# A change to a kernel

A Trainium2 kernel in raw Bass. Each change is traced through the code before it is run; then its result is given, and at the end why.

## The inputs

From the reference program:

~~~python
D_MODEL = 1024
BATCH = 1
SEQ = 512
DEPTH = 2
DEC_BATCH = 8
DEC_SEQ = 4
PAST_LEN = 2048
PAGE_SIZE = 128
N_MIXERS = 2
N_ATTN_LAYERS = (DEPTH + 1) // 2
N_CONV_LAYERS = DEPTH // 2
HEAD_DIM = 64
N_HEADS = D_MODEL // HEAD_DIM
N_KV_HEADS = 4
GQA_GROUP = N_HEADS // N_KV_HEADS
WINDOW = 128
BLOCK = WINDOW
WIN_BUF = min(WINDOW, PAST_LEN)
CONV_WIDTH = 31
D_CONV = D_MODEL
N_GROUPS = 4
EXPERTS_PER_GROUP = 8
N_EXPERTS = N_GROUPS * EXPERTS_PER_GROUP
TOP_K_IN_GROUP = 2
D_EXPERT = D_MODEL // 4
EPS = 1e-6
NEG_INF = -1e30
kernel_name = 'hybrid_swa_sink_conformer_hmoe_step'
_drawn_inputs = setup_inputs
def setup_inputs(seed: int = 0) -> dict:
    key = jax.random.key(seed)
    ks = jax.random.split(key, 32)
    f32 = jnp.float32
    def nrm(k, shape, scale):
        return jax.random.normal(k, shape, f32) * scale
    qkv_out = (N_HEADS + 2 * N_KV_HEADS) * HEAD_DIM
    return {
        'x_prompt': nrm(ks[0], (BATCH, SEQ, D_MODEL), 1.0),
        'x_sample': nrm(ks[1], (DEC_BATCH, DEC_SEQ, D_MODEL), 1.0),
        'cache_k': nrm(ks[2], (N_ATTN_LAYERS, DEC_BATCH, WIN_BUF, N_KV_HEADS, HEAD_DIM), 1.0),
        'cache_v': nrm(ks[3], (N_ATTN_LAYERS, DEC_BATCH, WIN_BUF, N_KV_HEADS, HEAD_DIM), 1.0),
        'state_conv': nrm(ks[4], (N_CONV_LAYERS, DEC_BATCH, CONV_WIDTH - 1, D_CONV), 1.0),
        'w_qkv': nrm(ks[5], (N_ATTN_LAYERS, D_MODEL, qkv_out), D_MODEL ** -0.5),
        'w_o': nrm(ks[6], (N_ATTN_LAYERS, N_HEADS * HEAD_DIM, D_MODEL), (N_HEADS * HEAD_DIM) ** -0.5),
        'attn_sinks': nrm(ks[7], (N_ATTN_LAYERS, N_HEADS), 0.5),
        'w_pw1': nrm(ks[8], (N_CONV_LAYERS, D_MODEL, 2 * D_CONV), D_MODEL ** -0.5),
        'b_pw1': nrm(ks[9], (N_CONV_LAYERS, 2 * D_CONV), 0.02),
        'w_dw': nrm(ks[10], (N_CONV_LAYERS, CONV_WIDTH, D_CONV), CONV_WIDTH ** -0.5),
        'b_dw': nrm(ks[11], (N_CONV_LAYERS, D_CONV), 0.02),
        'conv_ln_g': 1.0 + nrm(ks[12], (N_CONV_LAYERS, D_CONV), 0.02),
        'conv_ln_b': nrm(ks[13], (N_CONV_LAYERS, D_CONV), 0.02),
        'w_pw2': nrm(ks[14], (N_CONV_LAYERS, D_CONV, D_MODEL), D_CONV ** -0.5),
        'b_pw2': nrm(ks[15], (N_CONV_LAYERS, D_MODEL), 0.02),
        'norm_mix_g': 1.0 + nrm(ks[16], (DEPTH, D_MODEL), 0.02),
        'norm_ffn_g': 1.0 + nrm(ks[17], (DEPTH, D_MODEL), 0.02),
        'w_group_router': nrm(ks[18], (DEPTH, D_MODEL, N_GROUPS), D_MODEL ** -0.5),
        'b_group_router': nrm(ks[19], (DEPTH, N_GROUPS), 0.01),
        'w_expert_router': nrm(ks[20], (DEPTH, D_MODEL, N_EXPERTS), D_MODEL ** -0.5),
        'b_expert_router': nrm(ks[21], (DEPTH, N_EXPERTS), 0.01),
        'w_gate': nrm(ks[22], (DEPTH, N_EXPERTS, D_MODEL, D_EXPERT), D_MODEL ** -0.5),
        'w_up': nrm(ks[23], (DEPTH, N_EXPERTS, D_MODEL, D_EXPERT), D_MODEL ** -0.5),
        'w_down': nrm(ks[24], (DEPTH, N_EXPERTS, D_EXPERT, D_MODEL), D_EXPERT ** -0.5),
        'final_norm_g': 1.0 + nrm(ks[25], (D_MODEL,), 0.02),
    }
def setup_inputs(seed=0):
    import zlib
    import numpy as np
    out = dict(_drawn_inputs(seed))
    spreads = {}
    factors = {}
    for name, (base, spread) in spreads.items():
        noise = np.random.default_rng([zlib.crc32(name.encode()), seed]).standard_normal(out[name].shape)
        drawn = base * np.exp(spread * noise) if base else spread * noise
        out[name] = jnp.asarray(drawn.astype(out[name].dtype))
    for name, factor in factors.items():
        out[name] = (out[name] * factor).astype(out[name].dtype)
    return out
~~~

## The kernel

This version passes the check below. Parts that the changes do not touch are left out, as marked.

~~~python
from contextlib import ExitStack
import numpy as np
import concourse.bass as bass
from concourse import mybir
from concourse.alu_op_type import AluOpType as ALU
F32 = mybir.dt.float32
F32R = mybir.dt.float32r
I32 = mybir.dt.int32
U32 = mybir.dt.uint32
ACT = mybir.ActivationFunctionType
AX_X = mybir.AxisListType.X
ds = bass.ds
P = 128
D = 1024
KT = D // P
NP, NB, NQ = 512, 8, 4
NS = NB * NQ
T = NP + NS
TH = T // 2
NT = 5
H, HKV, DH = 16, 4, 64
G4 = H // HKV
WIN = 128
CW = 31
HIST = CW - 1
SEG = HIST + NQ
UW = HIST + NP + NB * SEG
# ... lines 28 to 40 left out
V_MIX, V_FFN, V_BA, V_BG, V_BDW, V_LNG, V_LNB, V_BPW2, V_DW = 0, 2, 4, 5, 6, 7, 8, 9, 10
NV = V_DW + CW
PE_TAPS = 3
ACT_TAPS = 8
END_TAPS = 10
assert ACT_TAPS % 4 == 0
def rows_of(t):
    return P if t < 4 else NS
class Steps:
    def __init__(self, eng, sem, start=0):
        self.eng, self.sem, self.start, self.n = eng, sem, start, 0
# ... lines 52 to 61 left out
def after(eng, sem, n):
    if not (isinstance(n, int) and n <= 0):
        eng.wait_ge(sem, n)
def settle(eng, sem):
    eng.sem_inc(sem, 1)
def hybrid_step(nc, x_prompt, x_sample, cache_k, cache_v, state_conv, w_qkv, w_o, attn_sinks,
# ... lines 68 to 72 left out
    def sb(name, shape, dt=F32):
        return ctx.enter_context(nc.sbuf_tensor(name, shape, dt))
    in_use = []
    def sem(name):
        in_use.append(nc.alloc_semaphore(name))
        return in_use[-1]
# ... lines 79 to 82 left out
    with ctx:
        ps = ctx.enter_context(nc.psum_tensor("ps", [P, 8, 512], F32))
        x_T = sb("x_T", [P, KT, T])
        at = {}
# ... lines 87 to 92 left out
        areaA = sb("areaA", [P, KT * T])
        at["B"] = nc.sbuf_base
        areaB = sb("areaB", [P, KT * UW])
# ... lines 96 to 99 left out
        ident = sb("ident", [P, P])
        ones = sb("ones", [P, P])
        before = sb("before", [P, P])
        slot_no = sb("slot_no", [P, CAP])
        chan = sb("chan", [P, KT, NV])
# ... lines 105 to 115 left out
        def halves(name, shape, area, first=0):
# ... lines 117 to 123 left out
        eps_col = small[:, 0:1]
# ... lines 125 to 130 left out
        NK = WIN + NS
# ... lines 132 to 135 left out
        half = lambda a: a.rearrange("p (c t) -> p c t", c=2)
# ... lines 137 to 146 left out
        def first_columns(sp, name, w, at):
            columns_landed[name] = [nc.alloc_semaphore(f"{name}_weights_landed{s}") for s in range(2)]
            for s in range(2):
                sp.dma_start(wring[:, s], columns(w, at[s])).then_inc(columns_landed[name][s], 16)
# ... lines 151 to 158 left out
        def load_down(sp, l, e, s):
            sp.dma_start(ring_down(s), rows_by_partition(w_down, l, e)).then_inc(down_landed[l][s], 16)
# ... lines 161 to 167 stand in the diff
            o_high = halves("o_high", [P, KT, T], "ring", 13888)
            o_low = halves("o_low", [P, KT, T], "S")
            w = w_halves_A
            junk = scratch[:, 12352:13376]
            sq = areaB[:, 0:2 * T].rearrange("p (b t) -> p b t", b=2)
# ... lines 173 to 186 left out
            s_probs = h_flat[:, NB * NK:2 * NB * NK].rearrange("p (b s) -> p b s", b=NB)
            s_p_T = h_flat[:, 2560:3584].rearrange("p (b r) -> p b r", b=NB)
# ... lines 189 to 199 left out
                                axis=1).astype(np.float32)
            pick_dram = nc.inline_tensor(pick, "head_pick").ap()
# ... lines 202 to 207 stand in the diff
            w_high = [sem(f"mix_w_high{s}") for s in range(2)]
            w_ready = [sem(f"mix_w_ready{s}") for s in range(2)]
# ... lines 210 to 212 left out
            squared, rooted, inverted, diag_ready = sem("mix_squared"), sem("mix_rooted"), sem("mix_inverted"), sem("mix_diag_ready")
# ... lines 214 to 219 left out
            scored, top_step, topped, exped = sem("scored"), sem("top_step"), sem("topped"), sem("exped")
            sunk, sunk_exped, totalled, norm_step, normed = sem("sunk"), sem("sunk_exped"), sem("totalled"), sem("norm_step"), sem("normed")
            inv_step = sem("inv_step")
            probs_turned, probs_kept, mixed = sem("probs_turned"), sem("probs_kept"), sem("mixed")
            o_high_done, o_ready = sem("o_high_done"), sem("o_ready")
            s_scored, s_step, s_shifted, s_exped = sem("sample_scored"), sem("sample_step"), sem("sample_shifted"), sem("sample_exped")
            s_turned, s_new_turned, s_kept, s_new_kept = sem("sample_turned"), sem("sample_new_turned"), sem("sample_kept"), sem("sample_new_kept")
            s_mixed, s_normed = sem("sample_mixed"), sem("sample_normed")
            s_o_turned, s_o_kept, s_o_high, s_o_ready = sem("sample_o_turned"), sem("sample_o_kept"), sem("sample_o_high"), sem("sample_o_ready")
            added = [sem(f"w_o_added{s}") for s in range(2)]
# ... lines 230 to 233 left out
            score_bank = lambda a, n: ps[:, 2 + a, (n % 2) * 256:(n % 2 + 1) * 256]
            turned_bank = lambda n: ps[:, 4 + n % 2, :].rearrange("p (a c q) -> p a c q", a=2, c=2)
# ... lines 236 to 242 stand in the diff
            landed_by = lambda i: 32 * min(i // 2 + 1, 5) + 64 * max(i // 2 - 4, 0)
            def load_weights(sp, i):
# ... lines 245 to 249 left out
                elif i < Q0:
                    src = columns(w_qkv[0], 1024 + i * P)
                    for a in range(2):
                        sp.dma_start(wring[:, s, 4 * a:4 * a + 4], src[:, 4 * a:4 * a + 4]).then_inc(w_landed[s], 16)
# ... lines 254 to 258 left out
            with nc.Block() as block:
                @block.sync
                def _(sp):
                    for t in range(NT):
                        src = x_prompt2[t * P:(t + 1) * P, :] if t < 4 else x_sample2
                        sp.dma_start(x_in[0:rows_of(t), t, :], src).then_inc(x_landed[t], 16)
# ... lines 265 to 276 left out
                    for new, old in ((k_sample, cache_k), (v_sample, cache_v)):
                        sp.dma_start(new[0, :, 0:WIN - NQ].rearrange("b s g d -> b s (g d)"),
                                     old[0, :, NQ:WIN].rearrange("b s g d -> b s (g d)")).then_inc(kv_stored, 16)
# ... lines 280 to 352 left out
                    a.wait()
# ... lines 354 to 363 stand in the diff
                        if t >= 3:
                            pe.wait_ge(x_kept, t - 2)
                        for k in range(KT):
                            mm = pe.transpose(ps[:, b + k // 4, (k % 4) * P:(k % 4) * P + r],
                                              x_in[0:r, t, k * P:(k + 1) * P], ident[0:r, 0:r])
                        mm.then_inc(x_turned, 1)
                    TERMS = ((0, x_high), (0, x_low), (1, x_high))
                    def project(i, bank, ks, cs=(0, 1)):
                        s = i % 2
                        for k in ks:
                            for which, x in TERMS:
                                for c in cs:
                                    mm = pe.matmul(ps[:, bank + c, 0:TH], w[:, s, which, k, :], x[:, k, c * TH:(c + 1) * TH],
                                                   start=(k == 0 and which == 0 and x is x_high), stop=(k == KT - 1 and which == 1))
                        return mm
                    pe.wait_ge(x_ready, 3)
# ... lines 380 to 385 stand in the diff
                    pe.wait_ge(w_ready[1], 1)
                    project(1, 0, range(KT)).then_inc(projected[1], 1)
                    pe.wait_ge(diag_ready, NT)
                    pe.wait_ge(vals_kept, 1)
# ... lines 390 to 428 left out
                    def score(j, hf):
# ... lines 430 to 434 left out
                        for n in (2 * hf, 2 * hf + 1):
                            for a in range(2):
                                lo = DH * a
# ... lines 438 to 440 left out
                    def turn(j, n):
                        pe.wait_ge(normed, 4 * j + n + 1)
                        after(pe, probs_kept, 4 * j + n - 1)
                        for a in range(2):
                            for c in halves_of(n):
                                mm = pe.transpose(turned_bank(n)[:, a, c, :], probs[:, j % 2, n, a, c * P:(c + 1) * P], ident[:, :])
                        mm.then_inc(probs_turned, 1)
                    def mix(j, n):
                        pe.wait_ge(probs_kept, 4 * j + n + 1)
                        if n == 0:
                            after(pe, o_ready, j)
                            if j == 0:
                                pe.wait_ge(sink_ready, 5)
                        for c in halves_of(n):
                            for a in range(2):
                                g = 2 * (j // 4) + a
                                mm = pe.matmul(ps[DH * a:DH * a + DH, 6, n * P:(n + 1) * P], v_rows[:, n - 1 + c, g * DH:(g + 1) * DH],
                                               p_T[:, (4 * j + n) % 3, a, c, :], start=(c == halves_of(n)[0]), stop=(c == 1))
                        mm.then_inc(mixed, 1)
                    def sample_scores():
                        pe.wait_ge(q_kept, 8)
                        pe.wait_ge(k_kept, 2)
                        for b in range(NB):
                            for new in range(2):
                                for g in range(HKV):
                                    lo, m = DH * (g % 2), g // 2
                                    q = s_q_new[lo:lo + DH, b].rearrange("p k t -> p (k t)")
                                    keys = k_T[lo:lo + DH, m, NP:T] if new else s_keys_T[lo:lo + DH, b, m, :]
                                    at = slice(WIN, NK) if new else slice(0, WIN)
# ... lines 470 to 481 stand in the diff
                    def sample_mix():
                        pe.wait_ge(s_kept, 1)
                        pe.wait_ge(s_new_kept, 1)
                        pe.wait_ge(vcache_landed, 16)
                        for new in range(2):
                            for b in range(NB):
                                for g in range(HKV):
                                    out = ps[32 * g:32 * g + 32, 7, b * DH:(b + 1) * DH]
                                    rows = s_pn_T[:, b, 32 * g:32 * g + 32] if new else s_p_T[:, b, 32 * g:32 * g + 32]
                                    vals = v_rows[0:NS, 4, g * DH:(g + 1) * DH] if new else s_val_rows[:, b, g * DH:(g + 1) * DH]
                                    mm = pe.matmul(out, rows, vals, start=(new == 0 and b == 0), stop=(new == 1 and b == NB - 1))
                        mm.then_inc(s_mixed, 1)
# ... lines 494 to 500 stand in the diff
                        nxt = Q0 + j + 1
                        score(j, 0)
                        if j >= 2:
                            mix(j - 2, 3)
# ... lines 505 to 513 left out
                        if j >= 1:
                            mix(j - 1, 0)
                            turn(j - 1, 2)
                        if j < 7:
                            project(nxt, 0, range(4, KT)).then_inc(projected[nxt % 2], 1)
                        if j >= 1:
# ... lines 520 to 558 stand in the diff
                        back(n, 1).then_inc(projected[n % 2], 1)
                    for n in range(2, KT):
                        back(n, 0)
                        back(n, 1).then_inc(projected[n % 2], 1)
# ... lines 563 to 565 left out
                @block.scalar
                def _(act):
# ... lines 568 to 574 stand in the diff
                        nc.scalar.activation(x_T[:, :, t * P:t * P + r],
                                             ps[:, b:b + 2, :].rearrange("p b (k t) -> p (b k) t", t=P)[:, :, 0:r],
                                             ACT.Copy).then_inc(x_kept, 1)
                    def x_highs(t):
                        r = rows_of(t)
                        act.wait_ge(x_gain_done, t + 1)
                        nc.scalar.activation(x_high[:, :, t * P:t * P + r], x_gained[:, t % 2, :, 0:r], ACT.Copy).then_inc(x_high_done, 1)
                    def high(i):
# ... lines 583 to 585 left out
                        nc.scalar.activation(w[:, s, 0], wring[:, s], ACT.Copy).then_inc(w_high[s], 1)
# ... lines 587 to 595 left out
                    nc.scalar.activation(v_halves[:, 0], w_v, ACT.Copy).then_inc(v_high, 1)
# ... lines 597 to 602 left out
                    nc.scalar.activation(rstd_cols, ssq, ACT.Sqrt, scale=1.0 / D, bias=eps_col).then_inc(rooted, 1)
                    act.wait_ge(spread, 1)
                    nc.scalar.activation(rstd_row[:, 0:NP], ps[:, 6, :], ACT.Copy).then_inc(rstd_kept, 1)
                    nc.scalar.activation(rstd_row[:, NP:T], ps[:, 7, 0:NS], ACT.Copy).then_inc(rstd_kept, 1)
                    for t in range(NT):
                        r = rows_of(t)
                        act.wait_ge(v_projected, t + 1)
                        nc.scalar.activation(v_rows[0:r, t, :], ps[0:r, 2 + t % 2, 0:256], ACT.Copy,
                                             scale=rstd_cols[0:r, t:t + 1]).then_inc(v_kept, 1)
# ... lines 612 to 615 left out
                    for r in range(4):
                        act.wait_ge(keys_turned, r + 1)
                        nc.scalar.activation(s_keys_T[:, 2 * r:2 * r + 2].rearrange("p b m s -> p (b m s)"), ps[:, 6 + r % 2, :],
                                             ACT.Copy).then_inc(keys_kept, 1)
                    def exps(j, hf):
                        act.wait_ge(topped, 2 * j + hf + 1)
# ... lines 622 to 629 left out
                    def sink_exps(j):
                        act.wait_ge(sunk, j + 1)
                        nc.scalar.activation(gap[:, j % 2], gap[:, j % 2], ACT.Exp, scale=0.125).then_inc(sunk_exped, 1)
                    def keep(j, n):
# ... lines 634 to 637 left out
                        nc.scalar.activation(p_T[:, i % 3, :, c:2, :], turned_bank(n)[:, :, c:2, :], ACT.Copy).then_inc(probs_kept, 1)
                    def keep_out_high(j):
                        act.wait_ge(mixed, 4 * j + 4)
                        nc.scalar.activation(o_high[:, j, 0:NP], ps[:, 6, :], ACT.Copy).then_inc(o_high_done, 1)
# ... lines 642 to 655 left out
                    for b in range(NB):
                        if b == 0:
                            act.wait_ge(s_shifted, 2)
                        nc.scalar.activation(s_probs[:, b, :], s_probs[:, b, :], ACT.Exp, scale=0.125, bias=s_nbias[:, b:b + 1],
                                             accum_out=s_total[:, b:b + 1]).then_inc(s_exped, 1)
                        if b in (2, 4):
                            keep(7, (b - 2) // 2)
# ... lines 663 to 686 stand in the diff
                        after(v, x_ready, t - 1)
                        v.tensor_tensor(x_gained[:, t % 2, :, 0:r], x_T[:, :, t * P:t * P + r],
                                        chan[:, :, V_MIX:V_MIX + 1].to_broadcast([P, KT, r]), ALU.mult).then_inc(x_gain_done, 1)
                    def x_lows(t):
                        r = rows_of(t)
                        v.wait_ge(x_high_done, t + 1)
                        at = slice(t * P, t * P + r)
# ... lines 694 to 700 left out
                    for t in range(1, NT):
                        gain(t)
                        x_lows(t - 1)
                        if t == 3:
# ... lines 705 to 710 stand in the diff
                    v.reciprocal(rstd_cols, rstd_cols).then_inc(inverted, 1)
                    v.wait_ge(inverted, 1)
                    for t in range(NT):
                        r = rows_of(t)
# ... lines 715 to 723 left out
                    def keep_q(j):
# ... lines 725 to 727 left out
                        v.tensor_tensor(half(q_T[:, j % 2, :]), ps[:, 0:2, 0:TH], half(rstd_row[:, :]), ALU.mult).then_inc(norm_step, 1)
                        v.wait_ge(norm_step, j + 1)
                        v.tensor_copy(s_q_new[:, :, j, :], q_T[:, j % 2, NP:T].rearrange("p (b t) -> p b t", b=NB)).then_inc(q_kept, 1)
                    def tops(j, hf):
# ... lines 732 to 745 left out
                        v.tensor_scalar(nbias[:, j % 2, c], top[:, j % 2, c], -0.125, None, ALU.mult).then_inc(topped, 1)
                    def sink_gap(j):
                        v.tensor_tensor(gap[:, j % 2], sinks[:, j, :], top[:, j % 2], ALU.subtract).then_inc(sunk, 1)
                    def normalise(j):
# ... lines 750 to 753 left out
                        v.reciprocal(inv[:, j % 2], total[:, j % 2]).then_inc(inv_step, 1)
# ... lines 755 to 760 left out
                    def keep_out_low(j):
                        v.wait_ge(o_high_done, j + 1)
                        v.tensor_tensor(o_low[:, j, 0:NP], ps[:, 6, :], o_high[:, j, 0:NP].bitcast(F32), ALU.subtract).then_inc(o_ready, 1)
# ... lines 764 to 774 left out
                    v.tensor_copy(ks_out, ps[0:NS, 7, 256:512]).then_inc(k_kept, 1)
# ... lines 776 to 791 left out
                    for b in range(0, NB, 3):
                        n = min(3, NB - b)
                        rows = ps[:, (0, 1, 7)[b // 3], 0:n * NK].rearrange("p (b s) -> p b s", s=NK)
                        s.done(v.tensor_tensor(s_probs[:, b:b + n, :], rows, s_bias[:, b:b + n, :], ALU.add))
                    s.wait()
                    s.link(v.tensor_reduce(s_top, s_probs, AX_X, ALU.max))
# ... lines 798 to 818 stand in the diff
                        v.tensor_copy(s_o[lo:lo + DH, 4 * m:4 * m + 4, :].rearrange("p i (b t) -> p i b t", t=NQ),
                                      rows.rearrange("p b (i t) -> p i b t", i=G4)).then_inc(s_o_kept, 1)
                    v.wait_ge(s_o_high, 1)
# ... lines 822 to 829 stand in the diff
                            v.wait_ge(route_landed[0], 64)
                            v.tensor_tensor(w_route[:, :, :], w_route[:, :, :], chan[:, :, V_FFN:V_FFN + 1].to_broadcast([P, KT, NR]),
                                            ALU.mult).then_inc(route_scaled[0], 1)
        std, rstd = areaS[:, 0:T], areaS[:, T:2 * T]
        def norm_stage(name, prefetch=None):
            sq = areaS[:, 2 * T:4 * T].rearrange("p (b t) -> p b t", b=2)
            squared, used, rooted = sem(name + "_squared"), sem(name + "_used"), sem(name + "_rooted")
            with nc.Block() as block:
# ... lines 838 to 842 left out
                def _(act):
                    for k in range(KT):
                        if k >= 2:
                            act.wait_ge(used, k - 1)
                        nc.scalar.activation(sq[:, k % 2, :], x_T[:, k, :], ACT.Square).then_inc(squared, 1)
                    act.wait_ge(used, KT)
                    nc.scalar.activation(half(std), ps[:, 0:2, 0:TH], ACT.Sqrt, scale=1.0 / D,
                                         bias=eps_col).then_inc(rooted, 1)
                    act.wait_ge(rooted, 1)
# ... lines 852 to 911 left out
        def project_back_stage(name, w, w_halves, operand, norm, offset, l, rows_stored, stores):
            sq = areaB[:, 0:2 * T].rearrange("p (b t) -> p b t", b=2)
# ... lines 914 to 916 left out
            added = [sem(f"{name}_added{s}") for s in range(2)]
            squared, summed = sem(f"{name}_squared"), sem(f"{name}_summed")
            inverted, scaled, out = sem(f"{name}_inverted"), sem(f"{name}_scaled"), sem(f"{name}_operand_ready")
            route_landed[l], route_scaled[l] = sem(f"route_weights_landed{l}"), sem(f"route_weights_scaled{l}")
            with nc.Block() as block:
# ... lines 922 to 940 left out
                def _(pe):
# ... lines 942 to 948 stand in the diff
                        cols.multiply(pe, s, 0, first=s == 0)
                    def turn(n):
                        for s in range(2):
                            pe.wait_ge(added[s], n)
                            cols.multiply(pe, s, n)
                            sums(2 * n + s - 2, s, isinstance(n, int) and n == 1 and s == 0, False)
# ... lines 955 to 960 left out
                def _(v):
                    if norm:
                        v.reciprocal(ln_std, ln_std).then_inc(inverted, 1)
                    if norm:
                        v.wait_ge(inverted, 1)
                    def scale(k):
                        v.tensor_tensor(operand[:, k, :], operand[:, k, :], ln_std, ALU.mult).then_inc(scaled, 1)
                    cols.x_lows(v, operand, scale if norm else None)
                    def add(n, last):
                        for s in range(2):
# ... lines 971 to 974 left out
                            v.scalar_tensor_tensor(xs, ps[:, 2 * s:2 * s + 2, 0:TH], off, xs,
                                                   ALU.add, ALU.add).then_inc(added[s], 1)
# ... lines 977 to 985 left out
                def _(act):
                    cols.high(act, 0, 0)
                    for k in range(KT):
                        if norm:
                            act.wait_ge(scaled, k + 1)
                            nc.scalar.activation(operand[:, k, :], operand[:, k, :], ACT.Silu,
                                                 scale=chan[:, k, V_LNG:V_LNG + 1], bias=chan[:, k, V_LNB:V_LNB + 1]).then_inc(out, 1)
# ... lines 993 to 995 left out
                    def square(n, first, last):
                        for s in range(2):
                            if not last:
                                cols.high(act, s, n + 1)
                            act.wait_ge(added[s], n + 1)
# ... lines 1001 to 1008 left out
        def conv_stage():
# ... lines 1010 to 1017 left out
            inverted, scaled = sem("mix1_inverted"), sem("mix1_scaled")
# ... lines 1019 to 1035 left out
            with nc.Block() as block:
# ... lines 1037 to 1046 left out
                def _(pe):
# ... lines 1048 to 1061 left out
                    def taps(k, b, early, final=False):
# ... lines 1063 to 1070 left out
                        if final:
                            pe.wait_ge(end_diag_ready, END_TAPS)
                            for j in range(END_TAPS):
                                at = CW - END_TAPS + j
# ... lines 1075 to 1231 left out
        def layernorm_stage():
# ... lines 1233 to 1239 left out
            sq = areaS[:, 2048:2048 + 2 * T].rearrange("p (b t) -> p b t", b=2)
            centred, squared, summed = sem("ln_centred"), sem("ln_squared"), sem("ln_summed")
            rooted = sem("ln_rooted")
            with nc.Block() as block:
# ... lines 1244 to 1274 left out
                def _(act):
                    for k in range(KT):
# ... lines 1277 to 1279 left out
                        nc.scalar.activation(sq[:, k % 2, :], c_T[:, k, :], ACT.Square).then_inc(squared, 1)
                    act.wait_ge(summed, KT)
                    nc.scalar.activation(half(ln_std), ps[:, 2:4, 0:TH], ACT.Sqrt, scale=1.0 / D, bias=eps_col).then_inc(rooted, 1)
                    act.wait_ge(rooted, 1)
# ... lines 1284 to 1302 left out
        final_gain, final_gain_landed = areaC[:, 3 * D:4 * D], nc.alloc_semaphore("final_gain_landed")
# ... lines 1304 to 1326 left out
        def table_matmuls(pe, match_ready, j, table_made, bank):
            for c in range(2 * NT):
                pe.wait_ge(match_ready, 2 * NT * j + c + 1)
                for a in range(2):
                    mm = pe.matmul(table(bank)[a * CAP:(a + 1) * CAP, :], match[:, c, :], tagged[c // NT][:, c % NT, :],
# ... lines 1332 to 1338 stand in the diff
            h_out = areaB[:, 2048:2048 + 3 * D].rearrange("p (b n) -> p b n", b=3)
            logits_T = areaB[:, 5120:5120 + T - 256]
            rooted, logits_T_done, logits_T_kept = sem(f"rooted{l}"), sem(f"logits_T_done{l}"), sem(f"logits_T_kept{l}")
            logits_done, turned = sem(f"logits_done{l}"), sem(f"x_turned{l}")
            filled, step, exped = sem(f"route_filled{l}"), sem(f"route_step{l}"), sem(f"route_exped{l}")
            dif_ready, choice_ready, ranked = sem(f"route_dif_ready{l}"), sem(f"choice_ready{l}"), sem(f"ranked{l}")
# ... lines 1345 to 1351 stand in the diff
                @block.sync
# ... lines 1353 to 1372 left out
                def _(pe):
                    pe.wait_ge(route_scaled[l], 1)
                    for k in range(KT):
                        for c in range(2):
# ... lines 1377 to 1391 stand in the diff
                            mm = pe.transpose(ps[0:r, b + k // 4, (k % 4) * P:(k % 4 + 1) * P],
                                              h_T[:, k, t * P:t * P + r], ident[:, :])
                        mm.then_inc(turned, 1)
                    pe.wait_ge(logits_T_kept, 2)
                    for t in range(NT):
                        r, lo, at = rows_of(t), 64 * (t // 2 > 0), (t - 2 * (t // 2 > 0)) * P
# ... lines 1398 to 1404 left out
                    for u in range(NT):
                        mm = pe.matmul(ps[:, 3, (u + 1) * NE:(NT + 1) * NE].rearrange("p (t e) -> p t e", e=NE), ones[:, :],
                                       taken[:, u:u + 1, :].to_broadcast([P, NT - u, NE]), start=False, stop=(u == NT - 1))
                    mm.then_inc(ranked, 1)
# ... lines 1409 to 1415 stand in the diff
                        if t >= 3:
                            act.wait_ge(h_stored[t % 3], 16)
                        by_part = ps[0:r, b:b + 2, :].rearrange("p c n -> p (c n)").rearrange("t (p k) -> t k p", k=KT)
                        nc.scalar.activation(h_out[0:r, t % 3, :].rearrange("t (k p) -> t k p", k=KT), by_part,
                                             ACT.Copy, scale=rstd[0:r, t:t + 1]).then_inc(h_scaled, 1)
# ... lines 1421 to 1427 stand in the diff
                    nc.scalar.activation(g_exp, g_exp, ACT.Exp).then_inc(exped, 1)
# ... lines 1429 to 1431 left out
                def _(v):
# ... lines 1433 to 1435 left out
                    for k in range(KT):
# ... lines 1437 to 1445 stand in the diff
                        r = rows_of(t)
                        s.done(v.scalar_tensor_tensor(logits[0:r, t, :], route_rows(t)[0:r, :], rstd[0:r, t:t + 1], b_rows[0:r, :],
# ... lines 1448 to 1632 left out
                    def turn(x):
                        pe.wait_ge(gathered[x.s], 16 * x.q + 16)
                        after(pe, turned_kept, x.e - 1)
                        turn_rows(pe, x.s, x.odd).then_inc(turned, 1)
# ... lines 1637 to 1834 left out
                        def mix(t):
                            r = rows_of(t)
                            v.wait_ge(first_scaled, t + 1)
                            v.scalar_tensor_tensor(x_rows[0:r, t, :], pairs[0:r, t, 1, :], weight[0:r, NT + t:NT + t + 1],
                                                   x_rows[0:r, t, :], ALU.mult, ALU.add).then_inc(mixed, 1)
# ... lines 1840 to 1949 left out
    for i, shape in enumerate(_OUTS):
# ... lines 1951 to 1954 left out
~~~

## The check

Each version is built for the chip and then run in the instruction-level simulator with its race detector on. The run must end, and the outputs must be finite and agree with the reference within bounds. A version can fail by a data race, a semaphore race, a deadlock, NaN or inf, wrong values, a read of memory that it has not written, or a refusal by the build. The simulator fills memory that was never written with NaN and refuses most reads of bytes that still belong to an earlier tile.

## Change 1, to the kernel above

~~~diff
--- before.py
+++ after.py
@@ -161,7 +161,7 @@
         w_q = w_qkv[0][:, 0:1024].rearrange("(k p) (m a i c) -> m a i p k c", p=P, m=2, a=2, i=G4)
         def attention_stage():
             x_in = areaS[:, :].rearrange("p (t d) -> p t d", t=NT)
-            vals = areaA[0:NV, 0:D]
+            vals = areaB[0:NV, 0:D]
             x_high = halves("mix_x_high", [P, KT, T], "h_T")
             x_low = halves("mix_x_low", [P, KT, T], "C")
             v_halves = halves("v_halves", [P, 2, KT, 256], "ring", 8256)
@@ -202,6 +202,7 @@
             row_dram = nc.inline_tensor(row_vals, "row_values").ap()
             x_landed = [sem(f"x_landed{t}") for t in range(NT)]
             vals_landed, const_step, vals_turned, vals_kept = sem("vals_landed"), sem("const_step"), sem("vals_turned"), sem("vals_kept")
+            gain_landed, gain_turned, gain_kept = sem("gain_landed"), sem("gain_turned"), sem("gain_kept")
             x_turned, x_kept, x_gain_done = sem("x_turned"), sem("x_kept"), sem("x_gain_done")
             x_high_done, x_ready = sem("x_high_done"), sem("x_ready")
             w_landed = [sem(f"mix_w_landed{s}") for s in range(2)]
@@ -236,7 +237,6 @@
             keys_from = lambda n: P if n == 0 else 0
             halves_of = lambda n: (1,) if n == 0 else (0, 1)
             col = lambda a, n: 4 * (n // 2) + 2 * a + n % 2
-            out_banks = lambda n: 4 * (n % 2)
             s_scores = lambda b: ps[:, (0, 1, 7)[b // 3], (b % 3) * NK:(b % 3 + 1) * NK]
             Q0, O0, NW = 2, 10, 18
             w_back = w_o[0].rearrange("(m a i c) n -> m a c i n", m=2, a=2, i=G4)
@@ -354,10 +354,10 @@
                 @block.tensor
                 def _(pe):
                     pe.wait_ge(const_step, 9)
-                    pe.wait_ge(vals_landed, 8 * 16)
+                    pe.wait_ge(gain_landed, 16)
                     for k in range(KT):
-                        mm = pe.transpose(ps[:, 7, k * NV:(k + 1) * NV], vals[:, k * P:(k + 1) * P], ident[0:NV, 0:NV])
-                    mm.then_inc(vals_turned, 1)
+                        mm = pe.transpose(ps[:, 7, 2 * k:2 * k + 2], vals[0:2, k * P:(k + 1) * P], ident[0:2, 0:2])
+                    mm.then_inc(gain_turned, 1)
                     for t in range(NT):
                         r, b = rows_of(t), 2 * (t % 3)
                         pe.wait_ge(x_landed[t], 16)
@@ -380,6 +380,11 @@
                     pe.wait_ge(x_kept, 3)
                     pe.wait_ge(w_ready[0], 1)
                     project(0, 4, range(KT), (0,))
+                    pe.wait_ge(vals_landed, 7 * 16)
+                    pe.wait_ge(gain_kept, 1)
+                    for k in range(KT):
+                        mm = pe.transpose(ps[:, 7, k * NV:(k + 1) * NV], vals[:, k * P:(k + 1) * P], ident[0:NV, 0:NV])
+                    mm.then_inc(vals_turned, 1)
                     pe.wait_ge(x_ready, NT)
                     pe.wait_ge(x_kept, NT)
                     project(0, 4, range(KT), (1,)).then_inc(projected[0], 1)
@@ -470,12 +475,13 @@
                                     mm = pe.matmul(s_scores(b)[32 * g:32 * g + 32, at], q, keys, start=True, stop=True)
                         mm.then_inc(s_scored, 1)
                     def sample_turn():
-                        pe.wait_ge(topped, 16)
-                        pe.wait_ge(probs_kept, 32)
+                        pe.wait_ge(s_shifted, 1)
                         for b in range(NB):
                             pe.wait_ge(s_exped, b + 1)
-                            mm = pe.transpose(ps[:, 2 + b // 4, (b % 4) * P:(b % 4 + 1) * P], s_probs[:, b, 0:WIN], ident[:, :])
+                            mm = pe.transpose(ps[:, b // 4, (b % 4) * P:(b % 4 + 1) * P], s_probs[:, b, 0:WIN], ident[:, :])
                         mm.then_inc(s_turned, 1)
+                    def sample_new_turn():
+                        pe.wait_ge(probs_kept, 32)
                         for b in range(NB):
                             mm = pe.transpose(ps[0:NS, 4 + b // 4, (b % 4) * P:(b % 4 + 1) * P], s_probs[:, b, WIN:NK], ident[:, :])
                         mm.then_inc(s_new_turned, 1)
@@ -494,7 +500,7 @@
                     def sample_out_turn():
                         pe.wait_ge(s_normed, 2)
                         for b in range(NB):
-                            mm = pe.transpose(ps[:, 2 + b // 4, (b % 4) * P:(b % 4 + 1) * P],
+                            mm = pe.transpose(ps[:, b // 4, (b % 4) * P:(b % 4 + 1) * P],
                                               o_twice[:, b].rearrange("p a d -> p (a d)"), ident[:, :])
                         mm.then_inc(s_o_turned, 1)
                     for j in range(8):
@@ -520,39 +526,44 @@
                             mix(j - 1, 1)
                             turn(j - 1, 3)
                             mix(j - 1, 2)
-                    mix(6, 3)
-                    turn(7, 0)
-                    turn(7, 1)
-                    mix(7, 0)
-                    turn(7, 2)
-                    mix(7, 1)
-                    turn(7, 3)
-                    mix(7, 2)
-                    mix(7, 3)
                     OUT = ((0, o_high), (0, o_low), (1, o_high))
-                    def back(n, c):
+                    def back(n, c, ks=range(KT)):
                         s = n % 2
-                        if c == 0:
+                        if c == 0 and ks[0] == 0:
                             pe.wait_ge(w_ready[s], (O0 + n) // 2 + 1)
-                            after(pe, added[s], n // 2)
-                        for k in range(KT):
-                            if n == 0 and c == 0:
+                            after(pe, added[s], 2 * (n // 2))
+                        for k in ks:
+                            if n < 2 and c == 0:
                                 pe.wait_ge(o_ready, k + 1)
                             for which, o in OUT:
-                                mm = pe.matmul(ps[:, out_banks(n) + c, 0:TH], w[:, s, which, k, :], o[:, k, c * TH:(c + 1) * TH],
+                                mm = pe.matmul(ps[:, 2 + n % 2 + 2 * c, 0:TH], w[:, s, which, k, :], o[:, k, c * TH:(c + 1) * TH],
                                                start=(k == 0 and which == 0 and o is o_high), stop=(k == KT - 1 and which == 1))
                         return mm
                     def sums(k, first, last):
                         pe.wait_ge(x_squared, k + 1)
                         for c in range(2):
-                            mm = pe.matmul(ps[:, 6 + c, 0:TH], ones[:, :], sq[:, k % 2, c * TH:(c + 1) * TH],
+                            mm = pe.matmul(ps[64 * c:64 * c + 64, 6, 0:(256, T - 256)[c]], ones[:, 0:64], sq[:, k % 2, (0, 256)[c]:(256, T)[c]],
                                            start=first, stop=last)
                         mm.then_inc(summed, 1)
+                    mix(6, 3)
+                    pe.wait_ge(topped, 16)
+                    back(0, 0, range(0, 6))
+                    back(1, 0, range(0, 6))
+                    turn(7, 0)
+                    turn(7, 1)
+                    back(0, 0, (6,))
+                    mix(7, 0)
+                    turn(7, 2)
+                    back(1, 0, (6,))
+                    mix(7, 1)
+                    turn(7, 3)
                     sample_turn()
-                    pe.wait_ge(s_shifted, 1)
-                    back(0, 0)
+                    mix(7, 2)
+                    sample_new_turn()
+                    mix(7, 3)
+                    back(0, 0, (7,))
                     sample_mix()
-                    back(1, 0)
+                    back(1, 0, (7,))
                     sample_out_turn()
                     pe.wait_ge(s_o_ready, 1)
                     for n in range(2):
@@ -568,7 +579,7 @@
                     rows = [(V_MIX, norm_mix_g), (V_FFN, norm_ffn_g), (V_BA, b_pw1.rearrange("l (a n) -> (l a) n", a=2)),
                             (V_BDW, b_dw), (V_LNG, conv_ln_g), (V_LNB, conv_ln_b), (V_BPW2, b_pw2), (V_DW, w_dw[0])]
                     for at, src in rows:
-                        act.dma_start(vals[at:at + src.shape[0], :], src).then_inc(vals_landed, 16)
+                        act.dma_start(vals[at:at + src.shape[0], :], src).then_inc(gain_landed if at == V_MIX else vals_landed, 16)
                     def take(t):
                         r, b = rows_of(t), 2 * (t % 3)
                         act.wait_ge(x_turned, t + 1)
@@ -663,24 +674,24 @@
                     nc.scalar.activation(s_gap, s_gap, ACT.Exp, scale=0.125).then_inc(s_exped, 1)
                     keep(7, 2)
                     keep(7, 3)
+                    act.wait_ge(s_turned, 1)
+                    nc.scalar.activation(s_p_T.rearrange("p b r -> p (b r)"), ps[:, 0:2, :].rearrange("p c n -> p (c n)"),
+                                         ACT.Copy).then_inc(s_kept, 1)
                     keep_out_high(7)
-                    act.wait_ge(s_turned, 1)
-                    nc.scalar.activation(s_p_T.rearrange("p b r -> p (b r)"), ps[:, 2:4, :].rearrange("p c n -> p (c n)"),
-                                         ACT.Copy).then_inc(s_kept, 1)
                     act.wait_ge(s_o_kept, HKV)
                     nc.scalar.activation(o_high[:, :, NP:T], s_o, ACT.Copy).then_inc(s_o_high, 1)
                     for n in range(KT):
                         if n + 2 < KT:
                             high(O0 + n + 2)
-                        act.wait_ge(added[n % 2], n // 2 + 1)
+                        act.wait_ge(added[n % 2], 2 * (n // 2) + 2)
                         if n >= 2:
                             act.wait_ge(summed, n - 1)
                         nc.scalar.activation(sq[:, n % 2, :], x_T[:, n, :], ACT.Square).then_inc(x_squared, 1)
                 @block.vector
                 def _(v):
-                    v.wait_ge(vals_turned, 1)
-                    v.tensor_copy(chan[:, :, :].rearrange("p k n -> p (k n)"), ps[:, 7, 0:KT * NV]).then_inc(vals_kept, 1)
-                    v.wait_ge(vals_kept, 1)
+                    v.wait_ge(gain_turned, 1)
+                    v.tensor_copy(chan[:, :, 0:2], ps[:, 7, 0:2 * KT].rearrange("p (k n) -> p k n", n=2)).then_inc(gain_kept, 1)
+                    v.wait_ge(gain_kept, 1)
                     def gain(t):
                         r = rows_of(t)
                         v.wait_ge(x_kept, t + 1)
@@ -705,6 +716,8 @@
                             low(0)
                     x_lows(NT - 1)
                     low(1)
+                    v.wait_ge(vals_turned, 1)
+                    v.tensor_copy(chan[:, :, 2:NV], ps[:, 7, 0:KT * NV].rearrange("p (k n) -> p k n", n=NV)[:, :, 2:NV]).then_inc(vals_kept, 1)
                     v.wait_ge(v_high, 1)
                     v.tensor_tensor(v_halves[:, 1], w_v, v_halves[:, 0].bitcast(F32), ALU.subtract).then_inc(v_ready, 1)
                     v.wait_ge(rooted, 1)
@@ -798,21 +811,21 @@
                     s.link(v.tensor_scalar(s_top, s_top, s_sink8, None, ALU.max))
                     v.tensor_scalar(s_nbias, s_top, -0.125, None, ALU.mult).then_inc(s_shifted, 1)
                     v.tensor_scalar(s_gap, s_top, -1.0, s_sink8, ALU.mult, ALU.add).then_inc(s_shifted, 1)
+                    keep_out_low(6)
                     normalise(7)
-                    keep_out_low(6)
                     v.wait_ge(s_exped, NB + 1)
                     s.link(v.tensor_tensor(s_total, s_total, s_gap, ALU.add))
                     s.link(v.reciprocal(s_inv, s_total))
-                    keep_out_low(7)
                     v.wait_ge(s_new_turned, 1)
                     v.tensor_copy(s_pn_T.rearrange("p b r -> p (b r)"),
                                   ps[0:NS, 4:6, :].rearrange("p c n -> p (c n)")).then_inc(s_new_kept, 1)
+                    keep_out_low(7)
                     v.wait_ge(s_mixed, 1)
                     for a in range(2):
                         v.tensor_tensor(o_twice[:, :, a, :], ps[:, 7, :].rearrange("p (b d) -> p b d", d=DH),
                                         s_inv.unsqueeze(2).to_broadcast([P, NB, DH]), ALU.mult).then_inc(s_normed, 1)
                     v.wait_ge(s_o_turned, 1)
-                    spread_out = ps[:, 2:4, :].rearrange("p c (b r) -> p (c b) r", r=P)
+                    spread_out = ps[:, 0:2, :].rearrange("p c (b r) -> p (c b) r", r=P)
                     for g in range(HKV):
                         lo, m = DH * (g % 2), g // 2
                         rows = spread_out[lo:lo + DH, :, 32 * g + 16 * m:32 * g + 16 * m + 16]
@@ -822,8 +835,9 @@
                     v.tensor_tensor(o_low[:, :, NP:T], s_o, o_high[:, :, NP:T].bitcast(F32), ALU.subtract).then_inc(s_o_ready, 1)
                     for n in range(KT):
                         v.wait_ge(projected[n % 2], (O0 + n) // 2 + 1)
-                        v.tensor_tensor(half(x_T[:, n, :]), ps[:, out_banks(n):out_banks(n) + 2, 0:TH], half(x_T[:, n, :]),
-                                        ALU.add).then_inc(added[n % 2], 1)
+                        for c in range(2):
+                            v.tensor_tensor(x_T[:, n, c * TH:(c + 1) * TH], ps[:, 2 + n % 2 + 2 * c, 0:TH], x_T[:, n, c * TH:(c + 1) * TH],
+                                            ALU.add).then_inc(added[n % 2], 1)
                         if n + 2 < KT:
                             low(O0 + n + 2)
                         if n == 3:
@@ -942,7 +956,7 @@
                     def sums(k, s, first, last):
                         pe.wait_ge(squared, k + 1)
                         for c in range(2):
-                            mm = pe.matmul(ps[:, 6 + c, 0:TH], ones[:, :], sq[:, s, c * TH:(c + 1) * TH],
+                            mm = pe.matmul(ps[64 * c:64 * c + 64, 6, 0:(256, T - 256)[c]], ones[:, 0:64], sq[:, s, (0, 256)[c]:(256, T)[c]],
                                            start=first, stop=last)
                         mm.then_inc(summed, 1)
                     for s in range(2):
@@ -1332,7 +1346,7 @@
                                    start=(c == 0), stop=(c == 2 * NT - 1))
             mm.then_inc(table_made, 1)
         def route_stage(l):
-            std = areaB[:, 0:T]
+            std = areaB[:, 0:T - 256]
             rstd = small[:, 124:124 + NT]
             std_turned, inverted, gained = sem(f"std_turned{l}"), sem(f"rstd_ready{l}"), sem(f"x_gained{l}")
             h_scaled = sem(f"h_rows_scaled{l}")
@@ -1345,7 +1359,7 @@
             match_ready, table_made = sem(f"match_ready{l}"), sem(f"table_made{l}")
             h_stored = [sem(f"h_rows_stored{l}{b}") for b in range(3)]
             h_banks = (4, 6, 0)
-            std_cols = ps[:, 1, 300:300 + NT]
+            std_cols = lambda t: ps[:, 1, 300 + t:301 + t] if t < 2 else ps[:, 7, t - 2:t - 1]
             route_rows = lambda t: ps[:, 2, t * NR:(t + 1) * NR] if t < 2 else ps[:, 3, 320 + (t - 2) * NR:320 + (t - 1) * NR]
             rank_cols, count_cols = ps[:, 3, 0:NT * NE], ps[:, 3, NT * NE:(NT + 1) * NE]
             with nc.Block() as block:
@@ -1377,15 +1391,15 @@
                             mm = pe.matmul(ps[64 * c:64 * c + NR, 0, 0:(256, T - 256)[c]], w_route[:, k, :],
                                            x_T[:, k, (0, 256)[c]:(256, T)[c]], start=(k == 0), stop=(k == KT - 1))
                     mm.then_inc(logits_T_done, 1)
-                    pe.wait_ge(rooted, 1)
+                    pe.wait_ge(rooted, 2)
                     for t in range(NT):
-                        r = rows_of(t)
-                        mm = pe.matmul(std_cols[0:r, t:t + 1], std[0:1, t * P:t * P + r], ones[0:1, 0:1], start=True, stop=True)
+                        r, lo, at = rows_of(t), 64 * (t // 2 > 0), (t - 2 * (t // 2 > 0)) * P
+                        mm = pe.matmul(std_cols(t)[0:r, :], std[lo:lo + 1, at:at + r], ones[lo:lo + 1, 0:1], start=True, stop=True)
                     mm.then_inc(std_turned, 1)
                     def turn(t):
                         r, b = rows_of(t), h_banks[t % 3]
-                        if t == 2:
-                            pe.wait_ge(inverted, 2)
+                        if t == 1:
+                            pe.wait_ge(inverted, 3)
                         if t >= 3:
                             pe.wait_ge(h_scaled, t - 2)
                         for k in range(KT):
@@ -1409,7 +1423,9 @@
                     table_matmuls(pe, match_ready, 0, table_made, 3)
                 @block.scalar
                 def _(act):
-                    nc.scalar.activation(half(std), ps[:, 6:8, 0:TH], ACT.Sqrt, scale=1.0 / D, bias=eps_col).then_inc(rooted, 1)
+                    for lo, n in ((0, 256), (64, T - 256)):
+                        nc.scalar.activation(std[lo:lo + 1, 0:n], ps[lo:lo + 1, 6, 0:n], ACT.Sqrt, scale=1.0 / D,
+                                             bias=eps_col[lo:lo + 1]).then_inc(rooted, 1)
                     def keep(t):
                         r, b = rows_of(t), h_banks[t % 3]
                         act.wait_ge(turned, t + 1)
@@ -1421,7 +1437,7 @@
                     act.wait_ge(logits_T_done, 1)
                     nc.scalar.activation(logits_T[0:NR, 0:256], ps[0:NR, 0, 0:256], ACT.Copy).then_inc(logits_T_kept, 1)
                     nc.scalar.activation(logits_T[64:64 + NR, :], ps[64:64 + NR, 0, 0:T - 256], ACT.Copy).then_inc(logits_T_kept, 1)
-                    act.wait_ge(inverted, 2)
+                    act.wait_ge(inverted, 3)
                     for t in range(4):
                         keep(t)
                     act.wait_ge(dif_ready, 1)
@@ -1437,9 +1453,10 @@
                         v.tensor_scalar(h_T[:, k, :], x_T[:, k, :], chan[:, k, V_FFN + l:V_FFN + l + 1], None,
                                         ALU.mult).then_inc(gained, 1)
                     v.wait_ge(std_turned, 1)
-                    v.reciprocal(rstd[:, 0:4], std_cols[:, 0:4]).then_inc(inverted, 1)
-                    v.reciprocal(rstd[0:NS, 4:5], std_cols[0:NS, 4:5]).then_inc(inverted, 1)
-                    v.wait_ge(inverted, 2)
+                    v.reciprocal(rstd[:, 0:2], ps[:, 1, 300:302]).then_inc(inverted, 1)
+                    v.reciprocal(rstd[:, 2:4], ps[:, 7, 0:2]).then_inc(inverted, 1)
+                    v.reciprocal(rstd[0:NS, 4:5], std_cols(4)[0:NS, :]).then_inc(inverted, 1)
+                    v.wait_ge(inverted, 3)
                     v.wait_ge(logits_done, 1)
                     v.wait_ge(filled, 4)
                     for t in range(NT):
~~~

### Trace

1. The hunks in order.
- `vals` moves from `areaA` to `areaB[0:NV, 0:D]`.
- New semaphores `gain_landed`, `gain_turned`, `gain_kept`; `out_banks` is removed.
- PE start: only rows 0:2 of `vals` are transposed, into bank 7 columns 0:16.
- The full `vals` transpose moves behind `project(0, 4, ..., (0,))`.
- `sample_turn` splits in two. Banks 2,3 become 0,1 and the waits change; `sample_out_turn` also moves to 0,1.
- `back` takes `ks` and writes bank `2 + n % 2 + 2 * c`. `sums` packs into bank 6, on partitions 0:64 and 64:128. The PE tail is reordered.
- ACT: the `V_MIX` DMA counts on `gain_landed`; the `s_p_T` copy reads banks 0:2; the `added` wait doubles.
- DVE: `chan` is filled in two parts; the tail is reordered; two adds per `n`.
- `project_back_stage.sums` gets the same packing.
- `route_stage`: `std` is 288 wide, `std_cols(t)` sits in banks 1 and 7, `rooted` goes to 2 and `inverted` to 3.

2. `vals` in `areaB`. NV = 41 and D = 1024 columns fit in `KT * UW` = 8 × 814. `sq = areaB[:, 0:2 * T]` overlaps it, but the printed Square into `sq` follows `added`, far after the transposes. Other early users of `areaB` are left out.

3. DMA counts. There are eight rows: one DMA to `gain_landed` (16) and seven to `vals_landed` (112). Both waits are full counts. The late transposes read rows 0:41; rows 0:2 were covered by the earlier `gain_landed` wait on PE.

4. Bank 7 at the start. The gain transposes write columns 0:16 and increment `gain_turned`; DVE copies `chan[:, :, 0:2]`. `gain(t)` reads `V_MIX` = 0 after `gain_kept`. Can the late transposes (columns 0:328) hit that copy? `pe.wait_ge(gain_kept, 1)` closes it. The late DVE copy waits on `vals_turned`, and the existing `pe.wait_ge(vals_kept, 1)` precedes later writers of bank 7.

5. Cycle at the start? PE reaches the late transposes needing `x_ready` 3, `w_ready[0]` and `gain_kept`. DVE posts `x_lows(NT - 1)` and `low(1)` before it waits on `vals_turned`, so `x_ready` 5 and `w_ready[1]` arrive independently of it. No cycle forms.

6. Banks of `back`. (n even, c0) goes to 2, (odd, c0) to 3, (even, c1) to 4, (odd, c1) to 5. Banks 2,3 are score banks. `pe.wait_ge(topped, 16)` is the wait the old `sample_turn` used before writing those banks. Whether `exps` reads PSUM is in lines left out. `turn(7, n)` waits on `normed`, but `back(0, 0, range(0, 6))` precedes it, so this point stays open on unseen lines. The groups in 2 and 3 stay open while banks 4,5,6,0,1 are written, and the one in 3 also while bank 7 is. The Trainium skill (PSUM — Partial Sum Buffer) says a first matmul clears written-bits only in its own bank, so the partial sums survive. `start` fires at k = 0 only and `stop` at k = 7.

7. `o_ready` waits, run in order. k = 0..5 need `o_ready` 6, from `keep_out_low(5)`; the loop tail is left out, but `mix(6, 0)` already waited for 6. `back(0, 0, (6,))` needs 7 from `keep_out_low(6)`, now before `normalise(7)`, and needs only `mix(6, 3)` and ACT's `keep_out_high(6)`. `turn(7, 0)` waits on `normalise(7)`, which comes after `keep_out_low(6)`, which needs `mix(6, 3)`, already issued. `back(0, 0, (7,))` needs 8. DVE reaches `keep_out_low(7)` after `s_new_turned`, and PE posts that and `mix(7, 3)` earlier. The chain is acyclic. `w_ready[1]` is now needed earlier (count 6); the lines posting it are left out.

8. Sample turns. `sample_turn` writes banks 0,1, which held `s_scores`; `s_shifted` 1 follows DVE's linked reads. It needs `s_exped` 8. On ACT, `keep(7, 0)` and `keep(7, 1)` sit among those exps and need turns PE issued before. `sample_new_turn` writes 4,5 after `probs_kept` 32, from `keep(7, 3)` ahead of ACT's `s_turned` wait. `sample_out_turn` overwrites 0,1 after `s_normed`, which follows `s_mixed`, which follows `s_kept`. `back(0, 1)` writes bank 4 after `sample_mix` waited on `s_new_kept`. ACT reads 0:2 while DVE reads 4:6, so the banks are disjoint.

9. `added`. Two increments per `n`, all from DVE. For n = 2, PE waits `added[0]` 2 (both halves of n = 0); for n = 7, `added[1]` 6. ACT waits 2 for n = 0 and 8 for n = 7, the final count. Slices match `back`'s banks.

10. `sums`. c = 0 covers tokens 0:256 on partitions 0:64; c = 1 covers 256:544 (288 columns) on 64:128. The quadrants differ, so both `start` flags are independent. Bank 6 was last read by `keep_out_low(7)`, which PE waited for.

11. Route, ACT. Sqrt reads one partition at 0 and at 64; `rooted` reaches 2. `std` ends at column 288, well below `h_out` at 2048.

12. Route, PE. (lo, at): t0 (0, 0), t1 (0, 128), t2 (64, 0), t3 (64, 128), t4 (64, 256, r = 32), ending at 288. K = 1 operands start at partition 0 or 64, so there are two row tiles. The Trainium skill (PSUM — Partial Sum Buffer) warns that different row tiles must not write one bank together. Here row 0 writes bank 1 and row 64 writes bank 7, which respects it. Bank 7 is free since `sums` no longer uses it. Each `start=True` clears bits, not data, and nothing accumulates.

13. Reciprocals. t0,1 come from bank 1 columns 300:302, t2,3 from bank 7 columns 0:2, t4 from column 2 rows 0:32. All were written. `h_banks` = (4, 6, 0): turn 1 writes 6,7 and now waits `inverted` 3. Turn 2 writes 0,1 later on PE, so that wait also covers it; bank 6's Sqrt readers are covered by `rooted` 2. Is bank 0's logits copy ordered before turn 2? The removed wait did not cover it, and `pe.wait_ge(logits_T_kept, 2)` stands directly after the definition of `turn`, whose calls are left out.

14. Weighing. Every changed count has a matching producer, every moved bank has a wait on its last reader, and no cycle appears in the printed lines. The riskiest new access is `back(0, 0, range(0, 6))` into score banks 2,3, closed by `pe.wait_ge(topped, 16)`, the guard that served those banks before. A race from unseen lines is possible but not shown. The version should pass.

Verdict before the run: it passes the check (chance of passing: 72 in 100).

### Result

The version passed the check.

## Why change 1 passed

A near version failed with a data race:

~~~text
PsumBankConflict: PSUM bank conflict (core 0): PE WRITE(ps) and the earlier DVE READ(ps) both use PSUM bank 3, partitions 0-31, and nothing orders them: the earlier instruction is DVE instruction #339 and engine PE is only synchronized with DVE instructions through #328.
Prior Instruction I-2985 : DVE Reciprocal out=[dt.float32@small_set+128:[[160, 32], [1, 1]]] in=[dt.float32@ps_set+1978:[[4096, 32], [1, 1]]]  update:S[rstd_ready0]++1
[cut]
~~~

From that version to this one (the hunks that bear on the fault; 4 others are left out):

~~~diff
--- before.py
+++ after.py
@@ -1360,5 +1360,5 @@
             h_stored = [sem(f"h_rows_stored{l}{b}") for b in range(3)]
             h_banks = (4, 6, 0)
-            std_cols = lambda t: ps[:, 1, 300 + t:301 + t] if t < 2 else ps[:, 3, 440 + t - 2:441 + t - 2]
+            std_cols = lambda t: ps[:, 1, 300 + t:301 + t] if t < 2 else ps[:, 7, t - 2:t - 1]
             route_rows = lambda t: ps[:, 2, t * NR:(t + 1) * NR] if t < 2 else ps[:, 3, 320 + (t - 2) * NR:320 + (t - 1) * NR]
             rank_cols, count_cols = ps[:, 3, 0:NT * NE], ps[:, 3, NT * NE:(NT + 1) * NE]
@@ -1399,5 +1399,5 @@
                     def turn(t):
                         r, b = rows_of(t), h_banks[t % 3]
-                        if t == 2:
+                        if t == 1:
                             pe.wait_ge(inverted, 3)
                         if t >= 3:
@@ -1455,5 +1455,5 @@
                     v.wait_ge(std_turned, 1)
                     v.reciprocal(rstd[:, 0:2], ps[:, 1, 300:302]).then_inc(inverted, 1)
-                    v.reciprocal(rstd[:, 2:4], ps[:, 3, 440:442]).then_inc(inverted, 1)
+                    v.reciprocal(rstd[:, 2:4], ps[:, 7, 0:2]).then_inc(inverted, 1)
                     v.reciprocal(rstd[0:NS, 4:5], std_cols(4)[0:NS, :]).then_inc(inverted, 1)
                     v.wait_ge(inverted, 3)
~~~

The tightest place is `route_stage`, where DVE takes reciprocals of `std_cols` in PSUM while PE goes on writing. The rule comes from the Trainium skill (PSUM — Partial Sum Buffer): two engines must be kept apart per bank and 32-partition quadrant, even on disjoint columns. The message applies the same rule.

In the near version `std_cols(4)` lay in bank 3, column 442. The message's read at `ps_set+1978` is 3 × 512 + 442 on 32 partitions, and its output `small_set+128` is `rstd[0:NS, 4:5]` (124 + 4). Bank 3 also holds `route_rows(t)` for t ≥ 2 and `rank_cols`. The PE instruction is cut from the message; it is likely the write of `route_rows` after `pe.wait_ge(logits_T_kept, 2)`. The printed PE wait on `inverted` sat at `t == 2` in `turn` and had not been passed at that write.

This version puts those columns in bank 7. Bank 1 cannot take them: the matmuls at `lo` = 64 are another row tile than those at `lo` = 0, which the same page forbids in one bank unsynchronised. The first printed writer that reuses bank 7 is `turn(1)`, with b = 6 writing banks 6 and 7, and `if t == 1: pe.wait_ge(inverted, 3)` holds it until all three reciprocals finish. A chip run: not run.

The trace in hindsight. Step 13 decided it: bank 7 is guarded by `inverted` 3 at `turn(1)`; step 12 supplied the row-tile split. One false phrase, step 7: "needs only `mix(6, 3)` and ACT's `keep_out_high(6)`". `keep_out_low(6)` also stands behind the DVE lines that read the sample scores and post `s_shifted` twice. Step 14 ranked `back` into banks 2,3 as riskiest; the near run failed in `route_stage`. Step 6 omitted that the old guard also held `probs_kept` 32. Steps 2, 6, 7 and 13 rested on left-out lines: early users of `areaB`, `exps`, `w_ready[1]` 6, the calls of `turn`. The pass settles these four for the simulator.

To carry over. When a small PSUM result moves into spare columns of a bank, list every later PE write to that bank and quadrant, whatever its columns, and find a PE wait on the reader's final count ahead of the first one.
